# A change to a kernel

A Trainium2 kernel in raw Bass. Each change is traced through the code before it is run; then its result is given, and at the end why.

## The inputs

From the reference program:

~~~python
D_MODEL = 1024
BATCH = 1
SEQ = 1024
DEPTH = 1
HEAD_DIM = 64
ATTN_WIDTH = 3 * D_MODEL // 4
N_ATTN_HEADS = ATTN_WIDTH // HEAD_DIM
CONV_WIDTH = D_MODEL - ATTN_WIDTH
MIX_WIDTH = ATTN_WIDTH + CONV_WIDTH
IN_WIDTH = 4 * ATTN_WIDTH + 4 * CONV_WIDTH
CONV_K = 3
DILATED_PATTERNS = ((128, 1), (512, 4), (2048, 16))
BLOCK = 128
ROPE_THETA = 10000.0
NORM_EPS = 1e-6
N_MEM = 256
EPS = 1e-6
MLSTM_HEADS = 4
MLSTM_HEAD_DIM = D_MODEL // MLSTM_HEADS
MLSTM_DIM = MLSTM_HEADS * MLSTM_HEAD_DIM
MLSTM_CHUNK = 128
CONV_WIDTH_2 = 4
SGU_GROUPS = 8
SGU_GROUP_DIM = D_MODEL // SGU_GROUPS
SGU_DIM = SGU_GROUPS * SGU_GROUP_DIM
SGU_CHUNK = 128
N_BRANCH = 2
IN_WIDTHS = (2 * MLSTM_DIM, MLSTM_DIM, MLSTM_DIM, MLSTM_HEADS, MLSTM_HEADS, SGU_DIM, SGU_DIM, N_BRANCH * D_MODEL)
IN_DIM = sum(IN_WIDTHS)
SPLIT_POINTS = tuple(int(s) for s in np.cumsum(IN_WIDTHS)[:-1])
XATTN_HEADS = 4
XATTN_HEAD_DIM = D_MODEL // XATTN_HEADS
XATTN_DIM = XATTN_HEADS * XATTN_HEAD_DIM
def setup_inputs(seed=0):
    out = dict(first_inputs(seed))
    for name, value in second_inputs(seed + 1).items():
        if name != "x":
            out[name + "_2"] = value
    return out
def setup_inputs(seed=0):
    import zlib
    import numpy as np
    out = dict(_drawn_inputs(seed))
    spreads = {}
    factors = {'norm_post_g': 4.059,
     'norm_mix_g_2': 3.753,
     'b_gate_2': 8.0,
     'conv_b_2': 49.031,
     'mh_norm_g_2': 6.629,
     'sgu_norm_g_2': 8.0,
     'b_s_2': 5.117,
     'norm_x_g_2': 8.0,
     'norm_mem_g_2': 8.0,
     'norm_moe_g_2': 3.042,
     'b_rg_2': 34.19,
     'b_re_2': 19.67,
     'norm_f_g_2': 7.917}
    for name, (base, spread) in spreads.items():
        noise = np.random.default_rng([zlib.crc32(name.encode()), seed]).standard_normal(out[name].shape)
        drawn = base * np.exp(spread * noise) if base else spread * noise
        out[name] = __import__('jax').numpy.asarray(drawn.astype(out[name].dtype))
    for name, factor in factors.items():
        out[name] = (out[name] * factor).astype(out[name].dtype)
    return out
~~~

## The kernel

This version passes the check below. Parts that the changes do not touch are left out, as marked.

~~~python
from contextlib import ExitStack
import numpy as np
import concourse.bass as bass
from concourse import mybir
F32 = mybir.dt.float32
F32R = mybir.dt.float32r
I32 = mybir.dt.int32
U32 = mybir.dt.uint32
ALU = mybir.AluOpType
ACT = mybir.ActivationFunctionType
AX = mybir.AxisListType.X
P = 128
D = 1024
S = 1024
KC = D // P
NT = S // P
# ... lines 17 to 24 left out
MH, MD, MV = 4, 256, 257
# ... lines 26 to 59 left out
class Tally:
    def __init__(self, nc, ctx, name):
        self.sem, self.n = ctx.enter_context(nc.semaphore(name)), 0
# ... lines 63 to 66 left out
class Core:
    def __init__(self, nc, io, ctx):
        self.nc, self.io, self.ctx, self.in_use = nc, io, ctx, []
        self.small = ctx.enter_context(nc.sbuf_tensor("const_small", [P, CONST_AT["cos"]], F32))
        self.const_in, self.const_rest = (ctx.enter_context(nc.semaphore(n)) for n in ("const_in", "const_rest"))
        self.dve_chain = Tally(nc, ctx, "dve_chain")
        self.act_chain = Tally(nc, ctx, "act_chain")
        self.pool_chain = Tally(nc, ctx, "pool_chain")
    def sem(self, name):
        self.in_use.append(self.nc.alloc_semaphore(name=name))
        return self.in_use[-1]
# ... lines 78 to 92 left out
class Split:
    def __init__(self, nc, stack, name, shape, side=None):
        self.hi = stack.enter_context(nc.sbuf_tensor(f"{name}_hi", shape, F32R, side=side))
        self.lo = stack.enter_context(nc.sbuf_tensor(f"{name}_lo", shape, F32R, side=side))
class Weights:
    def __init__(self, c, stack, tag, sources, groups, R=12, pre=KC, first=None, side=None):
        nc, tag = c.nc, f"{tag}_w"
        self.c, self.tag, self.sources, self.groups, self.R, self.pre = c, tag, sources, groups, R, pre
# ... lines 101 to 105 left out
        self.hi_done, self.lo_done = c.sem(f"{tag}_hi_done"), c.sem(f"{tag}_lo_done")
        self.chunk_used = c.sem(f"{tag}_chunk_used")
        self.done, self.freed = c.sem(f"{tag}_done"), c.sem(f"{tag}_freed")
        self.sems = self.raw_in + [self.hi_done, self.lo_done, self.chunk_used, self.done, self.freed]
# ... lines 110 to 114 left out
        self.last = {i: max((g for g, x in enumerate(groups) if x[0] == i), default=0) for i in range(len(sources))}
        self.n_chunks = KC * len(sources)
# ... lines 117 to 125 left out
        return self.lo1[:, slot, :] if slot < self.n_first else self.lo2[:, slot - self.n_first, :]
    def part(self, i0, i1):
# ... lines 128 to 134 stand in the diff
        for q in range(q0, 2 * len(self.sources) if q1 is None else q1):
            pieces, w = self.sources[q // 2]
            if q >= 2:
                sp.wait_ge(self.lo_done, 4 * (q - 1))
            at, k0 = 0, KC // 2 * (q % 2)
            for src in pieces:
                wide = src.shape[-1]
                sp.dma_start(self.half(q, w)[:, :, at:at + wide], src[:, k0:k0 + KC // 2, :]
                             ).then_inc(self.raw_in[q % 2], 16)
                at += wide
    def round_hi(self, engine, emit, n):
        w = self.sources[n // KC][1]
        q = n // (KC // 2)
        engine.wait_ge(self.raw_in[q % 2], self.landed[q])
        if n >= self.R:
            i, k = divmod(n - self.R, KC)
            if k == KC - 1:
                engine.wait_ge(self.done, self.last[i] + 1)
            else:
                engine.wait_ge(self.chunk_used, (KC - 1) * i + k + 1)
        emit(self.hi(n)[:, 0:w], self.half(q, w)[:, n % (KC // 2), :]).then_inc(self.hi_done, 1)
    def take_lo(self, engine, emit, n):
        w = self.sources[n // KC][1]
        engine.wait_ge(self.hi_done, n + 1)
        emit(self.lo(n)[:, 0:w], self.half(n // (KC // 2), w)[:, n % (KC // 2), :],
             self.hi(n)[:, 0:w].bitcast(F32), ALU.subtract).then_inc(self.lo_done, 1)
    def prepare(self, pool, n0=0, n1=None):
# ... lines 162 to 169 stand in the diff
            return
# ... lines 171 to 173 left out
        if g == 0:
            for n in range(self.pre, KC):
# ... lines 176 to 191 left out
class Banks:
    N = 4
    def __init__(self, c, stack, tag):
        self.c, self.tag = c, tag
        self.two = [stack.enter_context(c.nc.psum_tensor(f"{tag}_ps", [P, 2, BANK], F32)), None]
    def extend(self, stack):
        self.two[1] = stack.enter_context(self.c.nc.psum_tensor(f"{self.tag}_ps_rest", [P, 2, BANK], F32))
    def __call__(self, g):
        return self.two[g % 4 // 2][:, g % 2, :]
def run_ahead(pe, weights, hT, banks, steps):
    for g, k in steps:
        i, kind, a, w, t = weights.groups[g]
        if g == weights.first[i]:
            pe.wait_ge(weights.lo_done, KC * i + k + 1)
# ... lines 206 to 212 left out
def matmul_groups(pe, weights, hT, ps, n_banks, span=None, begun=0):
# ... lines 214 to 263 left out
    weights = Weights(c, stack, "p1", sources, groups, R=11, pre=0)
    weights.at = at
    return weights
class HeadBuffers:
    def __init__(self, c, stack):
        nc = c.nc
        with nc.sbuf_tensor("conv_z", [P, 4, S], F32) as self.conv_z:
            pass
        self.spare = stack.enter_context(nc.sbuf_tensor("att_first", [P, 3, S], F32R))
        self.logc = stack.enter_context(nc.sbuf_tensor("logc", [P, S], F32))[:, :]
        self.v_rows = stack.enter_context(nc.sbuf_tensor("att_v", [P, 2, 2 * BANK], F32R))
        self.v = self.v_rows[:, :, :].rearrange("p b (t d) -> p b t d", t=NT)
        self.q, self.k = [self.spare[:, 0, :], None], [self.spare[:, 1:3, :], None]
        self.logc_in = c.sem("logc_in")
        self.qk_in, self.v_in = [c.sem(f"att_qk_in{b}") for b in range(2)], [c.sem(f"att_v_in{b}") for b in range(2)]
# ... lines 279 to 281 left out
    def load_qk(self, engine, h, half, q_dram, k_dram):
        b, hp, at = h % 2, h // 2, slice(HD * (h % 2), HD * (h % 2) + HD)
        to = slice(HD * half, HD * half + HD)
        engine.dma_start(self.q[b][to, :].bitcast(F32), q_dram[half, hp, at, :]).then_inc(self.qk_in[b], 16)
        for part in range(2):
            engine.dma_start(self.k[b][to, part, :].bitcast(F32), k_dram[part, hp, at, :]).then_inc(self.qk_in[b], 16)
    def load_v(self, engine, h, v_dram):
        engine.dma_start(self.v[:, h % 2, :, :].bitcast(F32), v_dram[:, h * P:(h + 1) * P
                                                                     ].rearrange("(t p) d -> p t d", p=P)
                         ).then_inc(self.v_in[h % 2], 16)
def project_first(c, weights, hT, q_dram, k_dram, v_dram, mixT, heads):
# ... lines 293 to 297 left out
    NB, SLOTS = 4, 4
    n_xs, n_x, n_sq, n_gain = mixT[:, 0:2, :], mixT[:, 2:2 + SLOTS, :], mixT[:, 6, :], mixT[:, 7, :]
    with ExitStack() as s:
# ... lines 301 to 312 left out
        ps = s.enter_context(nc.psum_tensor("p1_ps", [P, NB, BANK], F32))
# ... lines 314 to 318 left out
        qk_out, v_out = [c.sem(f"qk_out{b}") for b in range(2)], [c.sem(f"v_out{b}") for b in range(2)]
# ... lines 320 to 394 left out
                def take_lo(g):
                    dve.wait_ge(rot_hi, g + 1)
                    if g >= 2:
                        dve.wait_ge(lo_out[g % 2], 32 * (g // 2))
                    nc.vector.tensor_tensor(qk_lo[:, g % 2, :, :], pt[:, g % 2, :].rearrange("p (j n) -> p j n", j=4),
                                            qk_hi[:, g % 2, :, :].bitcast(F32), ALU.subtract).then_inc(rot_lo, 1)
                def scale_rows(t):
                    dve.wait_ge(rms_ready, t + 1)
                    c.vstep(dve, nc.vector.reciprocal(ss[:, 2, t:t + 1], ss[:, 1, t:t + 1]))
                    if t == 0:
                        dve.wait_ge(g_in, 16)
                    if t >= 2:
                        dve.wait_ge(turned, t - 1)
                    nc.vector.scalar_tensor_tensor(n_xs[:, t % 2, :], n_x[:, t % SLOTS, :], ss[:, 2, t:t + 1], n_gain,
                                                   ALU.mult, ALU.mult).then_inc(scaled, 1)
# ... lines 410 to 559 left out
def attention(c, heads, q_dram, k_dram, v_dram, mixT, next_weights):
# ... lines 561 to 598 left out
    with ExitStack() as s:
# ... lines 600 to 613 left out
        logc_in, qk_in, v_in = heads.logc_in, heads.qk_in, heads.v_in
# ... lines 615 to 635 left out
        with nc.Block() as block:
# ... lines 637 to 738 left out
            def _(dve):
# ... lines 740 to 752 left out
                def take_lo(n):
                    g, j = group_of(n)
                    at = first_column(g, j)
                    dve.wait_ge(hi_kept, n + 1)
                    m = turn_at["block", n]
                    nc.vector.tensor_tensor(pT_lo[:, n % 4, at:], ps_t[:, m % 2, at:], pT_hi[:, n % 4, at:].bitcast(F32),
                                            ALU.subtract).then_inc(lo_kept, 1)
# ... lines 760 to 816 left out
def out_weights(c, stack, tag, w):
# ... lines 818 to 825 stand in the diff
        self.first_hi, self.first_lo = c.sem(f"{tag}_first_hi"), c.sem(f"{tag}_first_lo")
        self.sems = [self.done, self.rounded, self.rest, self.first_hi, self.first_lo]
    def multiply(self, pe, weights, cols):
        pe.wait_ge(self.first_lo, 1)
        for n in range(2):
            for k in range(KC):
                if k % 2 == 0:
                    pe.wait_ge(weights.lo_done, KC * n + k + 2)
                ins = products(pe, self.ps[:, n, :], (self.m_hi[:, 0, k, :], cols[:, k, 0:P]),
                               (weights.hi(KC * n + k), weights.lo(KC * n + k)), k == 0, k == KC - 1)
        ins.then_inc(self.done, 1)
def project_out(c, tag, weights, plain, cols, src, dst, gain, hT_lo=None, post_gain=None, next_weights=None, keep=None,
                router=None, early=None, ahead=None, begun=None):
    nc = c.nc
# ... lines 840 to 846 stand in the diff
        if post_gain is not None:
            pg = s.enter_context(nc.sbuf_tensor(f"{tag}_pg", [P, D], F32, side="right"))
        ss = s.enter_context(nc.sbuf_tensor(f"{tag}_ss", [P, 6, NT], F32, side="right"))
        eps = s.enter_context(nc.sbuf_tensor(f"{tag}_eps", [P, 1], F32, side="right"))
        if begun:
            second = s.enter_context(nc.psum_tensor(f"{tag}_ps_second", [P, 2, BANK], F32))
# ... lines 853 to 874 left out
        def rows(t):
# ... lines 876 to 878 left out
        with nc.Block() as block:
# ... lines 880 to 927 left out
            def _(pe):
# ... lines 929 to 962 left out
                if ahead:
                    banks, steps, at, tiles = ahead
# ... lines 965 to 1006 left out
            def _(dve):
                def take_lo(t):
                    dve.wait_ge(h_hi, t + 1)
                    nc.vector.tensor_tensor(tile(hT_lo, t), pt[:, :].rearrange("p (k n) -> p k n", k=KC),
                                            tile(cols, t).bitcast(F32), ALU.subtract).then_inc(h_lo, 1)
# ... lines 1012 to 1068 left out
SGU_PANELS, GATE_PANELS, QKV_PANELS = (0, 6), (6, 10), (10, 16)
def spatial_gate(c, weights, hT, ps, yb_dram, y_out):
    nc, io = c.nc, c.io
    groups = weights.groups
    span, halves, chunks = weights.part(*SGU_PANELS)
    per = len(span) // 3
    NB = 4
    yb_t = yb_dram.rearrange("(t p) d -> t p d", p=P)
    with ExitStack() as s:
# ... lines 1078 to 1092 left out
        with nc.Block() as block:
# ... lines 1094 to 1144 left out
                        nc.scalar.activation(ss[:, NT:], ss[:, 0:NT], ACT.Sqrt, scale=1.0 / D,
                                             bias=eps[:, :]).then_inc(rms_ready, 1)
# ... lines 1147 to 1152 stand in the diff
                dve.wait_ge(rms_ready, 1)
# ... lines 1154 to 1183 left out
def output_gate(c, weights, hT, ps, og_dram, y_out, out):
    nc, io = c.nc, c.io
    groups = weights.groups
    span, halves, chunks = weights.part(*GATE_PANELS)
    NB = 4
    og_t = og_dram.rearrange("(t p) d -> t p d", p=P)
    with ExitStack() as s:
        og = s.enter_context(nc.sbuf_tensor("og", [P, NT, D], F32))
# ... lines 1192 to 1196 left out
        with nc.Block() as block:
            @block.sync
            def _(sp):
# ... lines 1200 to 1202 left out
                for t in range(NT):
                    sp.wait_ge(gated, NT + t + 1)
                    sp.dma_start(og_t[t], og[:, t, :]).then_inc(out, 16)
# ... lines 1206 to 1232 left out
            def _(dve):
                dve.wait_ge(bias_in, 32)
                gates = 0
                for g in span:
# ... lines 1237 to 1246 left out
                    oo = og[:, t, n * BANK:(n + 1) * BANK]
                    c.vstep(dve, nc.vector.tensor_tensor(oo, oo, ga[:, g % NB, :], ALU.mult))
                    nc.vector.tensor_tensor(oo, oo, gain[:, n * BANK:(n + 1) * BANK], ALU.mult).then_inc(gated, 1)
R_I, R_F, R_B, R_A = range(4)
# ... lines 1251 to 1256 stand in the diff
        self.wide = stack.enter_context(c.nc.sbuf_tensor("ml_wide", [P, 2, 2 * MH * P], F32, side="right"))
        self.kept, self.landed = c.sem("ml_rows_kept"), [c.sem(f"ml_wide_in{b}") for b in range(2)]
    def rows(self, n):
        return self.wide[0:MH, n, :]
    def keep(self, engine):
        for n in range(2):
            engine.dma_start(self.dram[n], self.rows(n)).then_inc(self.kept, 16)
    def load(self, engine, t):
        for n in range(2):
            engine.dma_start(self.chunk(t, n), self.dram[n, :, t * P:(t + 1) * P].partition_broadcast(P)
                             ).then_inc(self.landed[t % 2], 16)
    def wait(self, engine, t):
# ... lines 1269 to 1275 stand in the diff
    span, halves, chunks_ = weights.part(*QKV_PANELS)
    NB, NSUB, TAPS = 4, 2 * D // P, 4
    g0 = span.start
    n_q, n_v = g0 + NT, g0 + NT + 2 * NSUB
    v_rows = v_dram.rearrange("(t p) d -> t p d", p=P)
    maxima, carry = wide_rows.rows(0), wide_rows.rows(1)
    with ExitStack() as s:
        rows = s.enter_context(nc.sbuf_tensor("ml_rows", [MH, 4, S], F32))
        m = s.enter_context(nc.sbuf_tensor("ml_m", [MH, NT + 1], F32))
# ... lines 1285 to 1291 stand in the diff
        wif_split = Split(nc, s, "w_if", [P, KC, 36])
# ... lines 1293 to 1296 left out
        small_in, if_in, wif_ready = c.sem("qkv_small_in"), c.sem("if_in"), c.sem("wif_ready")
        done, freed, if_done = weights.done, weights.freed, c.sem("if_done")
        pads, conv_ready, silu_done = c.sem("qk_pads"), c.sem("qk_conv_ready"), c.sem("qk_silu_done")
        qk_out, v_out = [c.sem(f"qk2_out{b}") for b in range(2)], [c.sem(f"v2_out{b}") for b in range(2)]
# ... lines 1301 to 1304 left out
        with nc.Block() as block:
# ... lines 1306 to 1311 stand in the diff
                pool.wait_ge(wif_ready, 1)
                for k in range(2):
                    at = IF_AT + 4 * k
                    with nc.allow_non_contiguous_dma(reason="8 columns, once"):
# ... lines 1316 to 1352 left out
            def _(act):
                def silu(j):
# ... lines 1355 to 1358 left out
                    act.dma_start(qk_dram[j], y[:, j % 2, :]).then_inc(qk_out[j % 2], 16)
# ... lines 1360 to 1413 left out
            def _(dve):
# ... lines 1415 to 1425 left out
                nc.vector.tensor_scalar(rows[:, R_T, :], rows[:, R_T, :], 1.0, None, ALU.add).then_inc(absd, 1)
# ... lines 1427 to 1451 left out
                nc.vector.tensor_scalar(rows[:, R_FLOOR, :], rows[:, R_FLOOR, :], -1.0, None, ALU.mult).then_inc(diffs, 1)
                for j in range(NSUB):
                    dve.wait_ge(freed, n_q + 2 * (j + 1))
                    if j >= 2:
                        dve.wait_ge(qk_out[j % 2], 16 * (j // 2))
# ... lines 1457 to 1464 left out
                dve.wait_ge(turned, 1)
# ... lines 1466 to 1472 stand in the diff
    with ExitStack() as s:
# ... lines 1474 to 1482 stand in the diff
        den = s.enter_context(nc.sbuf_tensor("ml_den", [P, 2], F32))
        ss = s.enter_context(nc.sbuf_tensor("ml_ss", [P, 3, MH], F32))
        eps = s.enter_context(nc.sbuf_tensor("ml_eps", [P, 1], F32))
        og = s.enter_context(nc.sbuf_tensor("ml_og", [P, 2, D], F32))
        yb = s.enter_context(nc.sbuf_tensor("ml_yb", [P, D], F32))
        never = s.enter_context(nc.sbuf_tensor("ml_never", [P, P], F32))
        p_s = out.ps[:, 1, :].rearrange("p (h n) -> p h n", h=MH)
# ... lines 1490 to 1496 stand in the diff
        n_done, c_done, m_turned = c.sem("ml_n_done"), c.sem("ml_c_done"), c.sem("ml_m_turned")
        e_pre, e_exp, se_ready = c.sem("ml_e_pre"), c.sem("ml_e_exp"), c.sem("ml_se_ready")
        kn_ready, q_scaled = c.sem("ml_kn_ready"), c.sem("ml_q_scaled")
        h_ready, c_ready = c.sem("ml_h_ready"), c.sem("ml_c_ready")
        rstd_ready, rows_scaled = c.sem("ml_rstd_ready"), c.sem("ml_rows_scaled")
        rms_ready, m_ready, m_kept = c.sem("ml_rms"), c.sem("ml_m_ready"), c.sem("ml_m_kept")
# ... lines 1503 to 1539 stand in the diff
                for t in range(NT):
                    if t + 1 < NT:
# ... lines 1542 to 1544 left out
                        c.gstep(pool, nc.gpsimd.tensor_tensor(m, m, og[:, t % 2, :], ALU.mult))
                        pool.wait_ge(yb_in, 16 * (t + 1))
                        nc.gpsimd.tensor_tensor(m, m, yb[:, :], ALU.add).then_inc(m_ready, 1)
                        pool.wait_ge(m_ready, t + 1)
                        pool.dma_start(yb[:, :], yb_t[t + 1]).then_inc(yb_in, 16)
                    if t + 2 < NT:
                        pool.dma_start(og[:, t % 2, :], og_t[t + 2]).then_inc(og_in[t % 2], 16)
# ... lines 1552 to 1555 left out
            def _(pe):
                def scores(t):
                    if t >= 1:
                        pe.wait_ge(se_ready, t)
                    pe.wait_ge(qk_in[t % 3], 32 * (t // 3 + 1))
# ... lines 1561 to 1580 left out
                for t in range(NT):
# ... lines 1582 to 1586 left out
                    pe.wait_ge(q_scaled, t + 1)
                    pe.wait_ge(v_in[t % 2], 16 * (t // 2 + 1))
                    for h in range(MH):
# ... lines 1590 to 1596 stand in the diff
                            ins = pe.matmul(p_n[:, u % 2, 0:MV], qs[:, t % 2, 2 * h + k, :], st[:, h, k, :],
                                            start=False, stop=(k == 1))
                        ins.then_inc(n_done, 1)
                        pe.wait_ge(kn_ready, u + 1)
                        if u >= 1:
# ... lines 1602 to 1608 stand in the diff
                pe.wait_ge(se_ready, NT)
                out.multiply(pe, next_weights, out_cols)
# ... lines 1611 to 1613 left out
            def _(dve):
                def gaps(t):
                    wide_rows.wait(dve, t)
# ... lines 1617 to 1622 left out
                    ins.then_inc(e_pre, 1)
                def weigh(t):
                    dve.wait_ge(e_exp, t + 1)
                    dve.wait_ge(s_done, t + 1)
                    if t >= 2:
                        dve.wait_ge(n_done, MH * (t - 1))
                    nc.vector.scalar_tensor_tensor(se[:, t % 2, :, :], e[:, :, :], R, p_s[:, :, :], ALU.mult, ALU.mult
                                                   ).then_inc(se_ready, 1)
                def scale_queries(t):
                    wide_rows.wait(dve, t)
                    dve.wait_ge(qk_in[t % 3], 32 * (t // 3 + 1))
                    if t >= 2:
                        dve.wait_ge(n_done, MH * (t - 1))
                    nc.vector.tensor_tensor(qs[:, t % 2, :, :].rearrange("p (h k) n -> p h k n", k=2),
                                            qk(t)[:, 0:KC, :].rearrange("p (h k) n -> p h k n", k=2),
                                            wide_rows.chunk(t, 1).unsqueeze(2).to_broadcast([P, MH, 2, P]),
                                            ALU.mult).then_inc(q_scaled, 1)
                def head(t, h):
                    u = MH * t + h
                    dve.wait_ge(n_done, u + 1)
                    n = p_n[:, u % 2, :]
                    if u >= 1:
                        dve.wait_ge(h_ready, u)
                    c.vstep(dve, nc.vector.tensor_scalar(den[:, 0:1], n[:, MD:MV], -1.0, cols[:, t, C_FLOOR, h:h + 1],
                                                         ALU.mult, ALU.max))
                    c.vstep(dve, nc.vector.tensor_tensor(den[:, 0:1], n[:, MD:MV], den[:, 0:1], ALU.max))
                    c.vstep(dve, nc.vector.reciprocal(den[:, 1:2], den[:, 0:1]))
                    if t >= 2 and h == 0:
                        dve.wait_ge(m_turned, t - 1)
                    nc.vector.tensor_scalar(hh[:, t % 2, h * MD:(h + 1) * MD], n[:, 0:MD], den[:, 1:2], None, ALU.mult
                                            ).then_inc(h_ready, 1)
                    dve.wait_ge(c_done, u + 1)
                    sh = st[:, h, :, :]
                    nc.vector.scalar_tensor_tensor(sh, sh, decay[:, h, t:t + 1], p_c[:, :, 0:MV], ALU.mult, ALU.add
                                                   ).then_inc(c_ready, 1)
# ... lines 1658 to 1662 left out
                def mix_last():
# ... lines 1664 to 1667 left out
                    for h in range(MH):
                        m, at = hh[:, t % 2, h * MD:(h + 1) * MD], slice(h * MD, (h + 1) * MD)
                        ins = nc.vector.scalar_tensor_tensor(m, m, ss[:, 2, h:h + 1], og[:, t % 2, at], ALU.mult, ALU.mult)
                    c.vstep(dve, ins)
                    nc.vector.tensor_tensor(hh[:, t % 2, :], hh[:, t % 2, :], yb[:, :], ALU.add).then_inc(m_ready, 1)
                def out_low(t, signal):
                    sl = slice(t * P, (t + 1) * P)
# ... lines 1675 to 1681 stand in the diff
                gaps(0)
                weigh(0)
                scale_queries(0)
                for t in range(NT):
# ... lines 1686 to 1690 left out
                    if t == NT - 1:
                        dve.wait_ge(out.first_hi, 1)
# ... lines 1693 to 1701 stand in the diff
                invert_rms(NT - 1)
                mix_last()
            @block.scalar
            def _(act):
                def exps(t):
                    act.wait_ge(e_pre, t + 1)
                    nc.scalar.activation(e[:, :, :], e[:, :, :], ACT.Exp, scale=-1.0).then_inc(e_exp, 1)
                def keys(t):
# ... lines 1710 to 1712 left out
                    for h in range(MH):
                        nc.scalar.activation(kn[:, h * MD:(h + 1) * MD], p_t[:, h * MD:(h + 1) * MD],
                                             ACT.Copy, scale=cols[:, t, C_WS, h:h + 1]).then_inc(kn_ready, 1)
                def scale_rows(t):
                    act.wait_ge(rstd_ready, t + 1)
                    for h in range(MH):
                        rows = hh[:, t % 2, h * MD:(h + 1) * MD]
                        ins = nc.scalar.activation(rows, rows, ACT.Copy, scale=ss[:, 2, h:h + 1])
                    ins.then_inc(rows_scaled, 1)
                def keep_mixed(t):
                    act.wait_ge(m_turned, t + 1)
                    nc.scalar.activation(mT[:, :, t * P:(t + 1) * P], p_t[:, :].rearrange("p (k n) -> p k n", k=KC),
                                         ACT.Copy).then_inc(m_kept, 1)
                def out_high(t, signal):
# ... lines 1727 to 1746 stand in the diff
                            act.wait_ge(rms_ready, t)
                        c.astep(act, nc.scalar.activation(sq[:, :], hh[:, t % 2, h * MD:(h + 1) * MD], ACT.Square,
# ... lines 1749 to 1770 left out
def memory_projections(c, weights, hT, ps, q_dram, qT, kT, v):
# ... lines 1772 to 1775 left out
    NB, TM = 4, NMEM // P
    with ExitStack() as s:
# ... lines 1778 to 1791 left out
            return slice(t * P, (t + 1) * P)
# ... lines 1793 to 1799 stand in the diff
                    sp.dma_start(x[:, t, :], mem_t[t]).then_inc(x_in, 16)
                sp.dma_start(gain[:, :], io["norm_mem_g_2"].partition_broadcast(P)).then_inc(x_in, 16)
                weights.load(sp, 2)
# ... lines 1803 to 1849 left out
                        act.dma_start(q_dram[4 * panel + a // P, :, t * BANK:(t + 1) * BANK], out).then_inc(q_out[g % NB], 16)
# ... lines 1851 to 1856 stand in the diff
                    c.vstep(dve, nc.vector.reciprocal(ss[:, 2, t:t + 1], ss[:, 1, t:t + 1]))
# ... lines 1858 to 1863 left out
def memory_attention(c, qT, kT, v, oT, next_weights):
    nc = c.nc
    steps = [(h, half, t) for h in range(4) for half in range(2) for t in range(4)]
    N, R = len(steps), MD ** -0.5
# ... lines 1868 to 1871 left out
        ps = s.enter_context(nc.psum_tensor("xa_ps", [P, 3, BANK], F32))
# ... lines 1873 to 1967 left out
def route(c, expert_weights, pl, bias, gates, slot_token, slot_row, extra_expert, n_rest, xg):
    nc = c.nc
    NR = NG + NE
    with ExitStack() as s:
# ... lines 1972 to 1983 left out
        v1, v2, r = sb("v1", [P, NT]), sb("v2", [P, NT]), sb("r", [P, NT])
# ... lines 1985 to 1995 left out
        pre, expd, chosen, cleared = c.sem("rt_pre"), c.sem("rt_expd"), c.sem("rt_chosen"), c.sem("rt_cleared")
# ... lines 1997 to 2117 left out
    def __init__(self, c, extra_expert):
        self.c, self.extra_expert, KF = c, extra_expert, FF // P
        self.w1s, self.w3s, self.w2s = [None, None], [None, None], [None, None]
        self.w1_in, self.w3_in, self.w2_in = ([c.sem(f"ex_{n}_in{j}") for j in range(2)] for n in ("w1", "w3", "w2"))
        self.w1 = c.io["w1_2"].rearrange("e (p k) f -> e p (k f)", k=KC)
        self.w3 = c.io["w3_2"].rearrange("e (p k) f -> e p (k f)", k=KC)
        self.w2 = c.io["w2_2"].rearrange("e (p k) d -> e p (k d)", k=KF)
    def allocate(self, stack, j, up=False, down=False):
# ... lines 2126 to 2134 left out
    def load(self, sp, b, up_lo=None, down_lo=None, up=True, down=True):
        if b < NE:
            at = slice(b, b + 1)
        else:
            at = bass.ds(sp.value_load(self.extra_expert[0:1, b - NE:b - NE + 1], min_val=0, max_val=NE - 1), 1)
        j = b % 2
        if up:
            if b >= 2:
                sp.wait_ge(up_lo, 4 * (b - 2) + 2)
            sp.dma_start(self.w1s[j][:, :], self.w1[at].rearrange("e p n -> (e p) n")).then_inc(self.w1_in[j], 16)
            if b >= 2:
                sp.wait_ge(up_lo, 4 * (b - 2) + 4)
            sp.dma_start(self.w3s[j][:, :], self.w3[at].rearrange("e p n -> (e p) n")).then_inc(self.w3_in[j], 16)
        if down:
            if b >= 2:
                sp.wait_ge(down_lo, 2 * (b - 2) + 2)
            sp.dma_start(self.w2s[j][:, :], self.w2[at].rearrange("e p n -> (e p) n")).then_inc(self.w2_in[j], 16)
def experts(c, weights, xn, y_rows, slot_token, slot_row, n_rest, xg, x3, tail, gates, out, routing):
    nc = c.nc
    KF, HALF, RING, NB = FF // P, KC // 2 * FF, 4, NE + 1
# ... lines 2155 to 2179 left out
    with ExitStack() as s:
# ... lines 2181 to 2217 left out
        with nc.Block() as block:
# ... lines 2219 to 2223 left out
                def load(i):
                    e = sp.value_load(weights.extra_expert[0:1, bass.ds(i + 1, 1)], min_val=0, max_val=NE - 1)
                    sp.wait_ge(r_free, i + 1)
                    for m, w in (("w1", weights.w1), ("w3", weights.w3), ("w2", weights.w2)):
                        sp.dma_start(raws[m][0][:, :], w[bass.ds(e, 1)].rearrange("e p n -> (e p) n")).then_inc(r_w_in, 16)
# ... lines 2229 to 2410 left out
            def _(dve):
                route_dve(dve)
                def take_lo(n):
                    m, b, half = pieces[n]
                    dve.wait_ge(hi_done, n + 1)
                    nc.vector.tensor_tensor(w_lo[:, n % RING, :], raw_half(n), w_hi[:, n % RING, :].bitcast(F32),
                                            ALU.subtract).then_inc(down_lo if m == "w2" else up_lo, 1)
# ... lines 2418 to 2504 left out
class Halves:
    def __init__(self, hi, lo):
        self.hi, self.lo = hi, lo
# ... lines 2508 to 2512 left out
def build(nc, io):
    def scratch(name, rows):
        return nc.dram_tensor(name, (rows, D), F32, kind="Internal").ap()
    x1, x2, x3, xn = (scratch(f"{n}_rows", S) for n in ("x1", "x2", "x3", "xn"))
    og, yb, y_rows = scratch("og_rows", S), scratch("yb_rows", S), scratch("y_rows", 2 * S)
    q1, k1, v1 = (nc.dram_tensor(n, shape, F32, kind="Internal").ap()
                  for n, shape in (("q1_columns", (2, AW // P, P, S)), ("k1_columns", (2, AW // P, P, S)),
                                   ("v1_rows", (S, 2 * AW))))
    qk2, v2 = (nc.dram_tensor(n, shape, F32, kind="Internal").ap()
               for n, shape in (("qk2_columns", (2 * D // P, P, S)), ("v2_rows", (S, D))))
    q3 = nc.dram_tensor("q3_columns", (KC, P, S), F32, kind="Internal").ap()
    with ExitStack() as ctx:
        c = Core(nc, io, ctx)
        def table(name, shape, dt=I32):
            return ctx.enter_context(nc.sbuf_tensor(name, shape, dt))
# ... lines 2528 to 2530 left out
        with ExitStack() as late:
            with ExitStack() as front:
                c.raw = front.enter_context(nc.sbuf_tensor("w_raw", [P, 2, KC // 2 * BANK], F32, side="right"))
                with nc.sbuf_tensor("plain_cols", [P, KC, S], F32, side="right") as plain:
                    pass
                cols = front.enter_context(nc.sbuf_tensor("split_cols", [P, KC, S], F32R, side="right"))
                with ExitStack() as left:
                    with ExitStack() as s:
                        with ExitStack() as s_heads:
                            heads = HeadBuffers(c, s_heads)
                            with ExitStack() as s1:
                                weights = first_weights(c, s1)
                                hT = Split(nc, s1, "hT", [P, KC, S])
# ... lines 2544 to 2546 left out
                        mixer = mixer_weights(c, left)
                        hT_lo = left.enter_context(nc.sbuf_tensor("h2T_lo", [P, KC, S], F32R))
                        banks = Banks(c, left, "mix")
                        steps = [(g, k) for g in range(2) for k in range(mixer.pre)]
                        project_out(c, "o1", weights, plain, cols, io["x"], x1, io["norm_mix_g_2"], hT_lo,
                                    post_gain=io["norm_post_g"], next_weights=mixer, ahead=(banks, steps, 9, 2))
                        banks.extend(left)
                    c.retire_semaphores(mixer.sems)
                    mixer.extend(left)
                    hT = Halves(cols, hT_lo)
                    yb_out, og_out = c.sem("sgu_y_out"), c.sem("og_out")
# ... lines 2558 to 2573 stand in the diff
                        project_out(c, "o2", weights, plain, cols, x1, x2, io["norm_x_g_2"], hT_lo, next_weights=memory,
                                    ahead=(banks, steps, 6, NT // 2), begun=begun)
                        banks.extend(left)
                    c.retire_semaphores(memory.sems)
                    memory.extend(left)
                    kT = front.enter_context(nc.sbuf_tensor("k3T", [P, KC, NMEM], F32, side="right"))
# ... lines 2580 to 2596 left out
def kernel(**inputs):
# ... lines 2598 to 2606 left out
    io = {n: nc.dram_tensor(n, a.shape, mybir.dt.from_np(a.dtype), kind="ExternalInput").ap() for n, a in arrays.items()}
    io["out"] = nc.dram_tensor("out", (S, D), F32, kind="ExternalOutput").ap()
# ... lines 2609 to 2611 left out
~~~

## The check

Each version is built for the chip and then run in the instruction-level simulator with its race detector on. The run must end, and the outputs must be finite and agree with the reference within bounds. A version can fail by a data race, a semaphore race, a deadlock, NaN or inf, wrong values, a read of memory that it has not written, or a refusal by the build. The simulator fills memory that was never written with NaN and refuses most reads of bytes that still belong to an earlier tile.

## Change 1, to the kernel above

~~~diff
--- before.py
+++ after.py
@@ -128,7 +128,7 @@
         end = min(i1 + 1, len(self.sources))
         g0 = self.first[i0]
         g1 = self.last[i1 - 1] + 1
-        return range(g0, g1), (2 * (i0 + 1), 2 * end), (self.pre if i0 == 0 else KC * (i0 + 1), KC * end)
+        return range(g0, g1), (2 * (i0 + 1), 2 * end), (KC if i0 == 0 else KC * (i0 + 1), KC * end)
     def half(self, q, w):
         return self.raw[:, q % 2, 0:KC // 2 * w].rearrange("p (k n) -> p k n", n=w)
     def load(self, sp, q0=0, q1=None):
@@ -162,8 +162,13 @@
         for n in range(n0, self.pre if n1 is None else n1):
             self.round_hi(pool, self.c.nc.gpsimd.tensor_copy, n)
             self.take_lo(pool, self.c.nc.gpsimd.tensor_tensor, n)
-    def take_los(self, pool, chunks=None):
-        for n in range(*(chunks or (self.pre, self.n_chunks))):
+    def take_first_los(self, dve):
+        for n in range(self.pre, KC):
+            self.take_lo(dve, self.c.nc.vector.tensor_tensor, n)
+    def take_los(self, pool, chunks):
+        if chunks[0] == KC:
+            pool.wait_ge(self.lo_done, KC)
+        for n in range(*chunks):
             self.take_lo(pool, self.c.nc.gpsimd.tensor_tensor, n)
     def before(self, act, g):
         if g >= len(self.groups):
@@ -818,8 +823,9 @@
     sources = [([by_chunks(w, n * BANK, (n + 1) * BANK)], BANK) for n in range(2)]
     return Weights(c, stack, tag, sources, [], R=2 * KC, pre=2 * KC, side="right")
 class OutStart:
-    def __init__(self, c, stack, tag, ps):
+    def __init__(self, c, stack, tag, ps, x):
         nc = c.nc
+        self.x = x
         self.m_hi = stack.enter_context(nc.sbuf_tensor(f"{tag}_m_hi", [P, 2, KC, P], F32R, side="right"))
         self.ps = ps
         self.done, self.rounded, self.rest = c.sem(f"{tag}_done"), c.sem(f"{tag}_rounded"), c.sem(f"{tag}_rest")
@@ -840,7 +846,7 @@
     src_t, dst_t = src.rearrange("(t p) d -> t p d", p=P), dst.rearrange("(t p) d -> t p d", p=P)
     with ExitStack() as s:
         m_hi = begun.m_hi if begun else s.enter_context(nc.sbuf_tensor(f"{tag}_m_hi", [P, 2, KC, P], F32R, side="right"))
-        x = s.enter_context(nc.sbuf_tensor(f"{tag}_x", [P, 2, D], F32, side="right"))
+        x = begun.x if begun else s.enter_context(nc.sbuf_tensor(f"{tag}_x", [P, 2, D], F32, side="right"))
         xs = s.enter_context(nc.sbuf_tensor(f"{tag}_xs", [P, D], F32, side="right"))
         junk = s.enter_context(nc.sbuf_tensor(f"{tag}_junk", [P, D], F32, side="right"))
         g = s.enter_context(nc.sbuf_tensor(f"{tag}_g", [P, D], F32, side="right"))
@@ -1147,6 +1153,7 @@
             @block.vector
             def _(dve):
                 nc.vector.memset(eps[:, :], EPS).then_inc(eps_ready, 1)
+                weights.take_first_los(dve)
                 dve.wait_ge(small_in, 64)
                 nc.vector.tensor_tensor(ws[:, :, :], ws[:, :, :], c.const("causal").unsqueeze(1).to_broadcast([P, 8, P]),
                                         ALU.mult).then_inc(ws_ready, 1)
@@ -1251,6 +1258,21 @@
 R_WS, R_T, R_FLOOR = R_I, R_A, R_B
 C_A, C_FLOOR, C_WS = range(3)
 NEVER = 1.0e4
+class FirstChunk:
+    def __init__(self, c, stack):
+        self.qk = stack.enter_context(c.nc.sbuf_tensor("ml_qk_first", [P, 2 * KC, P], F32, side="right"))
+        self.v = stack.enter_context(c.nc.sbuf_tensor("ml_v_first", [P, MH, MV], F32, side="right"))
+        self.qk_in, self.v_in = [c.sem(f"ml_qk_in{b}") for b in range(3)], [c.sem(f"ml_v_in{b}") for b in range(2)]
+    def columns(self):
+        return self.qk[:, :, :].rearrange("p (b j) n -> p b (j n)", b=2)
+    def load_qk(self, engine, qk_dram):
+        for j in (0, KC):
+            engine.dma_start(self.qk[:, j:j + KC, :], qk_dram[j:j + KC, :, 0:P].rearrange("j p n -> p j n")
+                             ).then_inc(self.qk_in[0], 16)
+    def load_v(self, engine, u, v_dram):
+        v = self.v if u % 2 == 0 else self.v_odd
+        engine.dma_start(v[:, :, 0:MD], v_dram[u * P:(u + 1) * P, :].rearrange("p (h d) -> p h d", h=MH)
+                         ).then_inc(self.v_in[u % 2], 16)
 class WideRows:
     def __init__(self, c, stack, dram):
         self.dram = dram
@@ -1269,7 +1291,7 @@
         engine.wait_ge(self.landed[t % 2], 32 * (t // 2 + 1))
     def chunk(self, t, n):
         return self.wide[:, t % 2, n * MH * P:(n + 1) * MH * P].rearrange("p (h n) -> p h n", h=MH)
-def project_qkv(c, weights, hT, ps, qk_dram, v_dram, wide_rows, cols, decay, og_out):
+def project_qkv(c, weights, hT, ps, qk_dram, v_dram, wide_rows, chunks, cols, decay, og_out):
     nc, io = c.nc, c.io
     w = io["w_in_2"]
     groups = weights.groups
@@ -1285,7 +1307,7 @@
         dec = s.enter_context(nc.sbuf_tensor("ml_decay", [MH, NT], F32))
         v_sb = s.enter_context(nc.sbuf_tensor("qkv_v", [P, 2, BANK], F32))
         z = s.enter_context(nc.sbuf_tensor("qk_z", [P, 2, S + 3], F32))
-        y = s.enter_context(nc.sbuf_tensor("qk_y", [P, 2, S], F32))
+        y = chunks.columns()
         cw = s.enter_context(nc.sbuf_tensor("qk_taps", [P, TAPS, NSUB], F32))
         cb = s.enter_context(nc.sbuf_tensor("qk_bias", [P, NSUB], F32))
         wif = s.enter_context(nc.sbuf_tensor("w_if", [P, KC, 36], F32))
@@ -1306,6 +1328,11 @@
             @block.sync
             def _(sp):
                 weights.load(sp, *halves)
+                for b in range(2):
+                    sp.wait_ge(v_out[b], 16 * (NT // 2 + 1))
+                    sp.wait_ge(qk_out[b], 16 * NSUB // 2)
+                chunks.load_qk(sp, qk_dram)
+                chunks.load_v(sp, 0, v_dram)
             @block.gpsimd
             def _(pool):
                 nc.gpsimd.memset(wif[:, :, :], 0.0).then_inc(wif_ready, 1)
@@ -1466,7 +1493,7 @@
                 nc.vector.tensor_copy(cols[:, :, C_A:C_FLOOR + 1, :], pc[:, :, C_A:C_FLOOR + 1, :])
                 nc.vector.tensor_scalar(cols[:, :, C_WS, :], pc[:, :, C_WS, :], MD ** -0.5, None, ALU.mult)
                 c.vstep(dve, nc.vector.tensor_copy(decay[:, :, :], pd[:, :, :]))
-def mlstm(c, qk_dram, v_dram, wide_rows, cols, decay, og_dram, yb_dram, mT, next_weights, out, out_cols):
+def mlstm(c, qk_dram, v_dram, wide_rows, chunks, cols, decay, og_dram, yb_dram, mT, next_weights, out, out_cols):
     nc, io = c.nc, c.io
     og_t, yb_t = og_dram.rearrange("(t p) d -> t p d", p=P), yb_dram.rearrange("(t p) d -> t p d", p=P)
     R = MD ** -0.5
@@ -1474,9 +1501,10 @@
         e = s.enter_context(nc.sbuf_tensor("ml_e", [P, MH, P], F32))
         se = s.enter_context(nc.sbuf_tensor("ml_se", [P, 2, MH, P], F32))
         st = s.enter_context(nc.sbuf_tensor("ml_state", [P, MH, 2, MV], F32))
-        two_chunks = s.enter_context(nc.sbuf_tensor("ml_qk", [P, 2, 2 * KC, P], F32))
+        second = s.enter_context(nc.sbuf_tensor("ml_qk", [P, 2 * KC, P], F32))
         qs = s.enter_context(nc.sbuf_tensor("ml_qs", [P, 2, KC, P], F32))
-        v = s.enter_context(nc.sbuf_tensor("ml_v", [P, 2, MH, MV], F32))
+        chunks.v_odd = s.enter_context(nc.sbuf_tensor("ml_v", [P, MH, MV], F32))
+        v = chunks.v, chunks.v_odd
         hh = s.enter_context(nc.sbuf_tensor("ml_hh", [P, 2, D], F32))
         kn = s.enter_context(nc.sbuf_tensor("ml_kn", [P, D], F32))
         sq = s.enter_context(nc.sbuf_tensor("ml_sq", [P, MD], F32))
@@ -1490,7 +1518,7 @@
         p_n = s.enter_context(nc.psum_tensor("ml_p_n", [P, 2, BANK], F32))
         p_t = s.enter_context(nc.psum_tensor("ml_p_t", [P, D], F32))
         p_c = s.enter_context(nc.psum_tensor("ml_p_c", [P, 2, BANK], F32))
-        qk_in, v_in = [c.sem(f"ml_qk_in{b}") for b in range(3)], [c.sem(f"ml_v_in{b}") for b in range(2)]
+        qk_in, v_in = chunks.qk_in, chunks.v_in
         og_in, yb_in = [c.sem(f"ml_og_in{b}") for b in range(2)], c.sem("ml_yb_in")
         start = c.sem("ml_start")
         s_done, k_turned = c.sem("ml_s_done"), c.sem("ml_k_turned")
@@ -1503,37 +1531,36 @@
         def qk(t):
             if t % 3 == 2:
                 return out.m_hi[:, :, :, :].bitcast(F32).rearrange("p a k n -> p (a k) n")
-            return two_chunks[:, t % 3, :, :]
+            return second[:, :, :] if t % 3 else chunks.qk[:, :, :]
         def load_chunk(engine, t, j0, j1):
             engine.dma_start(qk(t)[:, j0:j1, :], qk_dram[j0:j1, :, t * P:(t + 1) * P].rearrange("j p n -> p j n")
                              ).then_inc(qk_in[t % 3], 16)
         with nc.Block() as block:
             @block.sync
             def _(sp):
-                for t in range(NT + 1):
+                for t in range(1, NT + 1):
                     if t < NT:
                         if t >= 3:
                             sp.wait_ge(c_done, MH * (t - 2))
+                        load_chunk(sp, t, KC, 2 * KC)
                         load_chunk(sp, t, 0, KC)
-                        if t > 0:
-                            load_chunk(sp, t, KC, 2 * KC)
-                        if t >= 2:
-                            sp.wait_ge(e_pre, t - 1)
-                            sp.wait_ge(q_scaled, t - 1)
-                            wide_rows.load(sp, t)
-                    if t == 2:
-                        next_weights.load(sp, 0, 2)
-                    if t == NT - 1:
-                        next_weights.load(sp, 2)
                     u = t - 1
-                    if u >= 0:
+                    if u >= 1:
                         if u >= 2:
                             sp.wait_ge(c_done, MH * (u - 1))
-                        sp.dma_start(v[:, u % 2, :, 0:MD], v_dram[u * P:(u + 1) * P, :].rearrange("p (h d) -> p h d", h=MH)
-                                     ).then_inc(v_in[u % 2], 16)
+                        chunks.load_v(sp, u, v_dram)
+                    if 2 <= t < NT:
+                        sp.wait_ge(e_pre, t - 1)
+                        sp.wait_ge(q_scaled, t - 1)
+                        wide_rows.load(sp, t)
+                    if t == 3:
+                        next_weights.load(sp, 0, 2)
+                    if t == NT:
+                        next_weights.load(sp, 2)
             @block.gpsimd
             def _(pool):
                 ready = 0
+                pool.wait_ge(n_done, 1)
                 for t in range(2):
                     pool.dma_start(og[:, t, :], og_t[t]).then_inc(og_in[t], 16)
                 pool.dma_start(yb[:, :], yb_t[0]).then_inc(yb_in, 16)
@@ -1590,7 +1617,7 @@
                         u = MH * t + h
                         if u >= 2:
                             pe.wait_ge(h_ready, u - 1)
-                        pe.matmul(p_n[:, u % 2, 0:MV], se[:, t % 2, h, :], v[:, t % 2, h, :], start=True, stop=False)
+                        pe.matmul(p_n[:, u % 2, 0:MV], se[:, t % 2, h, :], v[t % 2][:, h, :], start=True, stop=False)
                         if t >= 1:
                             pe.wait_ge(c_ready, u - MH + 1)
                         for k in range(2):
@@ -1602,7 +1629,7 @@
                             pe.wait_ge(c_ready, u)
                         for k in range(2):
                             ins = pe.matmul(p_c[:, k, 0:MV], kn[:, (2 * h + k) * P:(2 * h + k + 1) * P],
-                                            v[:, t % 2, h, :], start=True, stop=True)
+                                            v[t % 2][:, h, :], start=True, stop=True)
                         ins.then_inc(c_done, 1)
                     if t >= 1:
                         turn_mixed(t - 1, t + 1)
@@ -1675,7 +1702,8 @@
                     nc.vector.tensor_tensor(out_cols[:, :, sl], mT[:, :, sl], out.m_hi[:, t, :, :].bitcast(F32),
                                             ALU.subtract).then_inc(signal, 1)
                 nc.vector.memset(eps[:, :], EPS)
-                nc.vector.memset(v[:, :, :, MD:MV], 1.0)
+                for b in range(2):
+                    nc.vector.memset(v[b][:, :, MD:MV], 1.0)
                 nc.vector.tensor_scalar(never[:, :], c.const("causal"), 1.0, -NEVER, ALU.subtract, ALU.mult)
                 nc.vector.memset(st[:, :, :, :], 0.0).then_inc(start, 1)
                 dve.wait_ge(start, 1)
@@ -1693,9 +1721,9 @@
                         out_low(0, out.first_lo)
                     head(t, 0)
                     head(t, 1)
+                    head(t, 2)
                     if t + 1 < NT:
                         weigh(t + 1)
-                    head(t, 2)
                     head(t, 3)
                 dve.wait_ge(out.rounded, 1)
                 out_low(1, out.rest)
@@ -1727,20 +1755,18 @@
                     act.wait_ge(m_kept, t + 1)
                     act.wait_ge(c_done, MH * (NT - 2))
                     nc.scalar.activation(out.m_hi[:, t, :, :], mT[:, :, t * P:(t + 1) * P], ACT.Copy).then_inc(signal, 1)
-                load_chunk(act, 0, KC, 2 * KC)
                 act.wait_ge(start, 1)
                 exps(0)
                 keys(0)
                 for t in range(NT):
                     if t >= 1:
                         keys(t)
+                        scale_rows(t - 1)
                     if t + 1 < NT:
                         exps(t + 1)
                     if t == NT - 2:
                         out_high(0, out.first_hi)
                         out_high(1, out.rounded)
-                    if t >= 1:
-                        scale_rows(t - 1)
                     for h in range(MH):
                         act.wait_ge(h_ready, MH * t + h + 1)
                         if h == 0 and t >= 1:
@@ -1793,7 +1819,7 @@
         with nc.Block() as block:
             @block.gpsimd
             def _(pool):
-                weights.take_los(pool)
+                weights.take_los(pool, (KC, weights.n_chunks))
             @block.sync
             def _(sp):
                 for t in range(TM):
@@ -1851,6 +1877,7 @@
             @block.vector
             def _(dve):
                 nc.vector.memset(eps[:, :], EPS).then_inc(eps_ready, 1)
+                weights.take_first_los(dve)
                 dve.wait_ge(x_in, 16 * (TM + 1))
                 for t in range(TM):
                     dve.wait_ge(rms_ready, t + 1)
@@ -2558,16 +2585,17 @@
                     spatial_gate(c, mixer, hT, banks, yb, yb_out)
                     output_gate(c, mixer, hT, banks, og, yb_out, og_out)
                     rows = front.enter_context(ExitStack())
+                    chunks = FirstChunk(c, rows)
                     wide_rows = WideRows(c, rows, nc.dram_tensor("wide_rows", (2, MH, S), F32, kind="Internal").ap())
                     ml_cols = rows.enter_context(nc.sbuf_tensor("ml_cols", [P, NT, 3, MH], F32, side="right"))
                     decay = rows.enter_context(nc.sbuf_tensor("ml_decays", [P, MH, NT], F32, side="right"))
-                    project_qkv(c, mixer, hT, banks, qk2, v2, wide_rows, ml_cols, decay, og_out)
+                    project_qkv(c, mixer, hT, banks, qk2, v2, wide_rows, chunks, ml_cols, decay, og_out)
                 with ExitStack() as left:
                     with rows, ExitStack() as s:
                         weights = out_weights(c, s, "o2", io["w_out_2"])
                         banks = Banks(c, left, "xp")
-                        begun = OutStart(c, s, "o2", banks.two[0])
-                        mlstm(c, qk2, v2, wide_rows, ml_cols, decay, og, yb, plain, weights, begun, cols)
+                        begun = OutStart(c, s, "o2", banks.two[0], chunks.columns())
+                        mlstm(c, qk2, v2, wide_rows, chunks, ml_cols, decay, og, yb, plain, weights, begun, cols)
                         memory = memory_weights(c, left)
                         hT_lo = left.enter_context(nc.sbuf_tensor("h3T_lo", [P, KC, S], F32R))
                         steps = [(g, k) for g in range(2) for k in range(memory.pre)]
~~~

### Trace

1. Hunks in diff order.
 - `part`: chunk start for `i0 == 0` goes from `self.pre` to `KC`.
 - `take_first_los` is added for DVE; `take_los` needs `chunks` and waits `lo_done >= KC` when they start at KC.
 - `OutStart` stores `x`; `project_out` takes `begun.x`.
 - `spatial_gate` DVE calls `take_first_los`.
 - `FirstChunk`: `ml_qk_first` (8192 B), `ml_v_first` (4112 B), five semaphores.
 - `project_qkv`: `y` becomes a view of `chunks.qk`; SP gains waits and three loads.
 - `mlstm`: buffers split; the SP loop starts at 1 and is reordered; Pool waits `n_done`; `v[t % 2]`; two memsets; `head(t, 2)` before `weigh(t + 1)`; ACT drops its load and moves `scale_rows`.
 - `memory_projections` splits its low parts likewise; `build` passes `chunks`.

2. Low parts: does each chunk have exactly one writer? `prepare` covers 0..pre-1, `take_first_los` covers pre..KC-1, and `take_los(pool, (KC, ...))` covers the rest. For `part(0, 6)` the range is 8..55, and `part(6, 10)` starts at 8*7 = 56. No gap and no overlap.

3. Can increments of `lo_done` by DVE and Pool meet one wait in either order? Pool does not reach chunk 8 before `pool.wait_ge(self.lo_done, KC)`, so DVE's increments up to 8 precede Pool's. The counts stay in chunk order for `pe.wait_ge(weights.lo_done, ...)`. Closed.

4. Does DVE block for ever in `take_first_los`? It waits `hi_done >= n + 1`; the highs come from `before(act, 0)`, which rounds pre..KC-1. Those n are below R = 12, or whatever R of at least KC the left-out constructors give, and raw halves 0 and 1 lie before `halves`, which begins at 2. In both places the `eps` memset that ACT waits for precedes the call. ACT's lines before its first `before` are left out; nothing printed makes it wait on a later DVE result there. The inputs are SBUF F32, legal for DVE.

5. `y` shape: `[P, 16, 128]` viewed as `"p b (j n)"` with b=2 gives `[P, 2, 1024]`, equal to the old `[P, 2, S]`. `begun.x` needs `[P, 2, D]`, the same. `project_out` o2 sits inside `with rows`, so the bytes are alive. Space: `project_qkv` and o2 each grow by about 4112 B net, while `mlstm` only moves buffers from left to right. The totals cannot be formed from the printed lines.

6. Does `load_qk` overwrite `y` while stores still read it, or read DRAM too soon? `silu` stores j = 0..15 to `qk_out[j % 2]`, eight each, total 128; SP waits `16 * NSUB // 2` = 128 on both. That is the full count, which the Trainium skill's DMA page states is the only value meaning all data landed. All 16 rows are in DRAM and `y` is free.

7. `v_out` is awaited only to `16 * (NT // 2 + 1)` = 80. Is row tile 0 complete? `n_q = g0 + NT` and `n_v = g0 + NT + 2 * NSUB` place eight groups before the q/k groups and the remaining ones after, so the V panels appear to be split as eight and eight. Stores 0 and 8 then carry tile 0; both are on b = 0, as first and fifth, and five stores make 80. Whether a sixth store on b = 0 follows the fifth depends on the reuse wait `v_out[b]` in left-out lines. With that wait, per-slot stores are serial and 80 is unambiguous. `load_v(0)` reads only rows 0..127.

8. `v` ones column: `load_v` writes `0:MD`, the memsets write `MD:MV`, disjoint bytes. Both memsets precede the `st` memset with `start` and `weigh(0)` on DVE. Consumers wait `v_in[0] >= 16` and `qk_in[0] >= 32`; `load_qk` supplies two DMAs. The semaphores are kept: no `retire_semaphores` stands between `FirstChunk` and `mlstm`.

9. SP loop by hand.
 - t=1: chunk 1 into `second`, no v.
 - t=2: chunk 2 into `m_hi`, `load_v(1)`, then `e_pre >= 1`, `q_scaled >= 1`, wide rows 2.
 - t=3: `c_done >= 4`, chunk 3 over `chunks.qk`; PE's chunk 0 is done and its `n` matmuls followed `q_scaled`. `load_v(2)` after `c_done >= 4`; weights 0..1 start.
 - t=7: `c_done >= 20`, chunk 7, `load_v(6)`, wide rows 7.
 - t=8: `c_done >= 24`, `load_v(7)`, then `next_weights.load(sp, 2)`.

 The last now waits for chunk 5 to be finished. If Pool blocked on weight chunk 8 before mixing what chunk 5 needs (tile 3), there would be a cycle; the `prepare` calls are in left-out lines 1552 to 1555, so this is not shown. Weights 0..1 at t=3 need chunk 0 and `q_scaled >= 2` only.

10. Pool's `n_done >= 1` comes from PE's first head, which needs se, qs and v, none of them from Pool's og or yb. No cycle.

11. ACT: `scale_rows(t - 1)` now stands before `exps(t + 1)` and waits `rstd_ready >= t`. DVE's `weigh(t + 1)` waits that exp. A cycle would arise if DVE inverted the RMS of t-1 after `weigh`. From line 1691 to the end of the loop no `invert_rms` is printed, so its loop call must lie in 1686 to 1690, before the heads. Its input comes from ACT's iteration t-1. Closed. `out_high` waits `c_done >= 24`, chunk 5, the last tenant of `m_hi`.

12. DVE order: `head(t, 2)` needs `c_done` of u = 4t+2, which PE reaches without `weigh(t + 1)`; the u heads before it suffice. No deadlock. Does PE still see `se` before use? For t <= 6, `scores(t + 1)` must lie in 1582 to 1586 and waits `se_ready >= t + 1`. For t=7 there is no further scores call. PE's u=28 waits `h_ready >= 27`, which is `head(6, 2)`; formerly that implied `weigh(7)`, now it does not. The wait on `se_ready` 8 printed after the loop is too late for that read. Whether 1582 to 1586 hold one for the last trip is left out, so the fault is possible but not established.

13. DRAM chunk 1.. and `x` reuse depend on phase ends unchanged by the diff. Riskiest new access: the reload of `chunks.qk` over `y`, closed by `sp.wait_ge(qk_out[b], 16 * NSUB // 2)`. Remaining doubt is a race on `se` at t=7, then the Pool schedule. Printed lines establish no fault; a pass is forecast with reserve.

Verdict before the run: it passes the check (chance of passing: 66 in 100).

### Result

The version failed with a data race.

~~~text
RaceCondition: Single-core race (core 0)
WRITE(w_if) without proper synchronization with prior op READ(og) that updates og_out to 128, but this WRITE only waited on og_out >= 0 since its last clear or decrement (576 increments before that are not counted). The prior op is SDMA packets on HWDGE queue of SP (qSPDynamicHW) engines 0,1,2,3,4,5,6,7,8,9,10,11,12,13,14,15 (#187 on engine 0).
Prior Instruction I-9373 :  SP DMACopy wait:S[og_gated]>=16 out=[dt.float32@og_rows_set+917504:[[1024, 128], [1, 1024]]] in=[dt.float32@og_set+7168:[[8192, 128], [1, 1024]]] queue=qSPDynamicHW mode=Copy oob_is_err=True cce_op=AluOpType.bypass single_packet=False ant_dge_precooked=True  update:S[og_out]+=16
Current Instruction I-10616 :  PL Memset out=[dt.float32@w_if_set:[[288, 128], [1, 288]]] mode=Const constant=0  update:S[wif_ready]++1
~~~

## Trying a fix

The message sets SP's last og store, tile 7, raising og_out to 128, against Pool's w_if memset; Pool is ordered behind no og_out count. og fills 32768 B. Ahead of w_if stand rows 16384, m and dec about 68, v_sb 4096, z 8216, y 8192, cw and cb 320: 37276. Making y a view of chunks.qk leaves 29084, likely inside og. A repair by waits must order the stores' completion before every new tenant; cw, cb and w_if_split moved too, and their writers are left out. SP's wait in output_gate does so through the phase end, one in Pool only for Pool. The reorder lost another implied order: at t=7 PE's h_ready >= 27 no longer implies weigh(7), so the se read gets its own wait.

~~~diff
--- before.py
+++ after.py
@@ -1211,4 +1211,5 @@
                     sp.wait_ge(gated, NT + t + 1)
                     sp.dma_start(og_t[t], og[:, t, :]).then_inc(out, 16)
+                sp.wait_ge(out, 16 * NT)
             @block.gpsimd
             def _(pool):
@@ -1613,4 +1614,5 @@
                     pe.wait_ge(se_ready, t + 1)
                     pe.wait_ge(q_scaled, t + 1)
+                    pe.wait_ge(se_ready, t + 1)
                     pe.wait_ge(v_in[t % 2], 16 * (t // 2 + 1))
                     for h in range(MH):
~~~

Eight stores of 16 make exactly 128, so output_gate ends only after og has been read, and the phase end should carry that to all engines. Of PE, weigh(t) needs only earlier work, so the se_ready wait should close no cycle. No bytes are added. Doubts: that the phase end orders Pool behind SP, Pool's weight schedule against SP at t=8, and hidden tenants shifted in mlstm. A pass is somewhat likelier than not. Chance of passing: 70 in 100.

The patched version passed the check.

The run confirms that ordering the `og` stores ahead of the next phase cures the reported race; nothing was run on a chip. It adds more order than needed: all of `project_qkv` now waits for the last stores. A wait before Pool's memset was another place, but the writers of `cw` and `cb` are in left-out lines, so it is not shown that this wait alone would have been enough. "only for Pool" is too narrow: an engine that waits for a later increment by Pool inherits the order. The claim that the `se` read needed its own wait at t = 7 is false: the first context line of the second hunk is `pe.wait_ge(se_ready, t + 1)`, which already stood there, so the hunk only repeats it. The first hunk alone removes the race.

## Why change 1 failed

The deciding rule, from message and skill: a write to reused SBUF has to be ordered after the last access to the old contents. Before the change it was placement, not a wait, that kept Pool's memset of `w_if` clear of the `og` stores: `w_if` began past the end of `og`. A chip could be harmed too: by the skill's DMA page only the full semaphore count shows that a DMA is done, and engines run independently, so zeros could reach `og_rows`.

The trace in hindsight. Step 5 went wrong by omission. Its sentence "The totals cannot be formed from the printed lines" holds for total space, but it treats the move of `qk_y` as a question of space only. It never asked which old tenant the later buffers now cover.

Step 13 repeats the slip: it applies "phase ends unchanged by the diff" to DRAM chunks and `x` alone, though other buffers moved under unchanged waits. Its "Printed lines establish no fault" passes over the declarations from `rows` to `wif` and Pool's first instruction, which point to this one. No step visited the memset.

The doubt of step 12 about `se` at t = 7 is refuted by the context of the patch: `pe.wait_ge(se_ready, t + 1)` was already among the left-out lines and runs on the last trip too. Step 9's "need chunk 0 and `q_scaled >= 2` only" is false in its "only": at t = 3 SP also waits for `e_pre >= 2` before it loads those weights. The Pool schedule of step 9 stands unchanged in the patched version, which ran to its end. The sums of 128 on `qk_out` in step 6 and 24 on `c_done` in step 9 recount correctly.

To carry over. When a change removes a buffer from a stack allocator, resizes it or moves it to the other side, recompute the offsets of the buffers opened after it, and check that each first write is ordered, directly or through other waits, after the last access, DMA reads included, of whatever held those bytes before.
